# A change to a kernel

A Trainium2 kernel in raw Bass. Each change is traced through the code before it is run; then its result is given, and at the end why.

## The inputs

From the reference program:

~~~python
D_MODEL = 1024
BATCH = 1
SEQ = 256
DEPTH = 2
N_EVEN = (DEPTH + 1) // 2
N_ODD = DEPTH // 2
D_FF = 2816
NORM_EPS = 1e-6
ATTN_HEADS = 8
HEAD_DIM = 64
ATTN_WIDTH = ATTN_HEADS * HEAD_DIM
ROT_DIM = HEAD_DIM // 4
ROPE_THETA = 500000.0
MOBA_BLOCK = 256
MOBA_TOPK = 3
MOBA_Q_CHUNK = 32
LRU_WIDTH = 512
LRU_HEADS = 8
LRU_HEAD_DIM = LRU_WIDTH // LRU_HEADS
LRU_CONV = 4
LRU_C = 8.0
AB_IN = 3 * ATTN_WIDTH + 2 * LRU_WIDTH
AB_OUT = ATTN_WIDTH + LRU_WIDTH
SC_WIDTH = D_MODEL
SC_CONV = 3
D_MIX = D_MODEL
S5_WIDTH = D_MIX // 2
S5_GROUP_CH = 16
S5_GROUPS = S5_WIDTH // S5_GROUP_CH
S5_STATE = 64
S5_CHUNK = 128
GLA_WIDTH = D_MIX - S5_WIDTH
GLA_HEADS = 4
GLA_DK = GLA_WIDTH // 2
GLA_HEAD_K = GLA_DK // GLA_HEADS
GLA_HEAD_V = GLA_WIDTH // GLA_HEADS
GLA_GATE_RANK = 16
GLA_GATE_TAU = 16.0
GLA_CHUNK = 64
IN_SPLITS = (S5_WIDTH, S5_WIDTH + GLA_DK, S5_WIDTH + 2 * GLA_DK, S5_WIDTH + 2 * GLA_DK + GLA_WIDTH, S5_WIDTH + 2 * GLA_DK + 2 * GLA_WIDTH)
N_EXPERTS = 8
def setup_inputs(seed=0):
    out = dict(first_inputs(seed))
    for name, value in second_inputs(seed + 1).items():
        if name != "x":
            out[name + "_2"] = value
    return out
def setup_inputs(seed=0):
    import zlib
    import numpy as np
    out = dict(_drawn_inputs(seed))
    spreads = {}
    factors = {'lru_gate_a_b': 7.186,
     'lru_gate_x_b': 7.593,
     'mod_b_2': 3.749,
     's5_lam_re_2': 64.0,
     's5_lam_im_2': 29.344,
     's5_log_dt_2': 32.472,
     's5_b_re_2': 33.512,
     's5_b_im_2': 43.824,
     's5_c_re_2': 46.816,
     's5_c_im_2': 40.544,
     's5_b_glu_2': 51.32,
     'gla_b_alpha_2': 8.0,
     'gla_head_gain_2': 5.431,
     'moe_b_router_2': 4.804,
     'ln_ffn_b_2': 3.464}
    for name, (base, spread) in spreads.items():
        noise = np.random.default_rng([zlib.crc32(name.encode()), seed]).standard_normal(out[name].shape)
        drawn = base * np.exp(spread * noise) if base else spread * noise
        out[name] = jnp.asarray(drawn.astype(out[name].dtype))
    for name, factor in factors.items():
        out[name] = (out[name] * factor).astype(out[name].dtype)
    return out
~~~

## The kernel

This version passes the check below. Parts that the changes do not touch are left out, as marked.

~~~python
from contextlib import ExitStack
import numpy as np
import concourse.bass as bass
from concourse import mybir
F32 = mybir.dt.float32
F32R = mybir.dt.float32r
I32 = mybir.dt.int32
ALU = mybir.AluOpType
ACT = mybir.ActivationFunctionType
AX = mybir.AxisListType
P = 128
S = 256
NT = S // P
D = 1024
KD = D // P
# ... lines 16 to 19 left out
NE = 8
BLK = 1024
EPS = 1e-6
LN_EPS = 1e-5
ALPHA = 4.0 ** 0.25
# ... lines 25 to 34 stand in the diff
FSTART = [0]
for kind, n in SUBS:
    FSTART.append(FSTART[-1] + (n if kind in ("ffn", "moe") else 0))
COLS = {}
_at = 0
for name, n in [("c", KD), ("norm_pre", 6 * KD), ("conv_w", 16), ("conv_b", 4), ("ga_b", 4),
                ("gx_b", 4), ("lam", 4), ("c_conv", 3 * KD), ("mod_b", 96), ("s5_d", 8),
# ... lines 42 to 45 left out
CONST = {}
# ... lines 47 to 52 left out
class Chain:
    def __init__(self, eng, sem):
        self.eng, self.sem, self.n, self.reg = eng, sem, 0, 0
    def link(self, ins):
        self.n += 1
        ins.then_inc(self.sem, 1)
        self.eng.wait_ge(self.sem, self.reg + self.n)
def ge(eng, sm, n, dyn=0):
    if not isinstance(dyn, int):
        eng.wait_ge(sm, dyn + n)
    elif n + dyn > 0:
        eng.wait_ge(sm, n + dyn)
def program(nc, A, out):
    with ExitStack() as ctx:
        def sb(name, shape, dt=F32):
            return ctx.enter_context(nc.sbuf_tensor(name, shape, dt))
        def sem(name):
            return ctx.enter_context(nc.semaphore(name))
        raw_gu = [sb(f"raw_gu{i}", [P, 2 * BLK]) for i in range(2)]
        raw_d = [sb(f"raw_d{i}", [P, BLK]) for i in range(2)]
        wh_gu = [sb(f"wh_gu{i}", [P, 2, KD, P], F32R) for i in range(2)]
        wl_gu = [sb(f"wl_gu{i}", [P, 2, KD, P], F32R) for i in range(2)]
        wh_d = [sb(f"wh_d{i}", [P, BLK], F32R) for i in range(2)]
        wl_d = [sb(f"wl_d{i}", [P, BLK], F32R) for i in range(2)]
        X = sb("residual", [P, NT, D])
        XH, XL = sb("xT_hi", [P, KD, S], F32R), sb("xT_lo", [P, KD, S], F32R)
        MH, ML = sb("mixT_hi", [P, KD, S], F32R), sb("mixT_lo", [P, KD, S], F32R)
        ROW = sb("rows", [P, 3 * D])
        cst = sb("const", [P, NCONST])
# ... lines 82 to 88 stand in the diff
        s5i = sb("s5i", [P, 32], I32)
        wau = sb("w_alpha", [16, S])
        RW = sb("router_w", [P, KD, NE])
        scr = sb("scratch", [P, 16384])
        PA = ctx.enter_context(nc.psum_tensor("acc", [P, 4, 512], F32))
        PB = ctx.enter_context(nc.psum_tensor("work", [P, 4, 512], F32))
        def C(name, i=0, n=1):
            return col[:, COLS[name][0] + i:COLS[name][0] + i + n]
# ... lines 97 to 99 left out
        ones, eps_rms, eps_ln = (small[:, i:i + 1] for i in range(3))
        ss, rs, mu, nmu = (small[:, 8 + 2 * i:10 + 2 * i] for i in range(4))
        lru_k, lru_t = small[:, 16:20], [small[:, 20 + 4 * i:24 + 4 * i] for i in range(5)]
        c_act = small[:, 40:48]
        smax, nmax, ssum, srec = (small[:, 48 + 4 * i:52 + 4 * i] for i in range(4))
        gss, grs = small[:, 64:72], small[:, 72:80]
        rt = [small[:, 80 + 16 * i:96 + 16 * i].rearrange("p (t e) -> p t e", t=NT) for i in range(8)]
        rt1 = [small[:, 208 + 2 * i:210 + 2 * i] for i in range(6)]
        def view(at, n):
            return scr[:, at:at + n]
        XN = view(0, 2048).rearrange("p (t d) -> p t d", t=NT)
        XTF = view(2048, 2048).rearrange("p (k s) -> p k s", k=KD)
        TMP = view(2048, 2048).rearrange("p (t d) -> p t d", t=NT)
        SG = [view(4096 + 256 * i, 256) for i in range(2)]
        HF = [view(4608 + 256 * i, 256) for i in range(2)]
        ACC = view(5120, 2048).rearrange("p (t d) -> p t d", t=NT)
# ... lines 116 to 121 stand in the diff
        PR = [view(5136 + 384 * i, 384) for i in range(2)]
        PT = [view(5904 + 384 * i, 384) for i in range(2)]
        XC, RR, II, AA, TH, UU = (view(6672 + 1024 * i, 1024) for i in range(6))
        ROT = view(12816, 2048).rearrange("p (k s) -> p k s", k=8)
        LGW = ROW[:, 1024:2048].rearrange("p (g t m) -> p g t m", g=2, t=4)
        CXT = [view(256 * i, 256) for i in range(2)]
        CM = [view(512 + 258 * i, 258) for i in range(2)]
        CY = [view(1100 + 256 * i, 256) for i in range(2)]
        UT = view(0, 1024).rearrange("p (k s) -> p k s", k=4)
        QG, KG = view(1024, 512), view(1536, 512)
        AL = view(2048, 256)
        VG = view(2304, 1024).rearrange("p (t d) -> p t d", t=NT)
        GO = view(3328, 1024).rearrange("p (t d) -> p t d", t=NT)
        BT, DF, QS, KS = (view(4352 + 512 * i, 512) for i in range(4))
        MT = view(6400, 1024)
        LT = view(7424, 512)
        GJ = view(7936, 128)
        SC = ROW[:, 0:1536].rearrange("p (w h i) -> p w h i", w=3, h=4)
        OG = ROW[:, 1536:2560].rearrange("p (t d) -> p t d", t=NT)
        HG = ROW[:, 2560:3072]
        SBM = [view(1024 + 512 * i, 512).rearrange("p (c t m) -> p c t m", c=2, t=2) for i in range(2)]
        W = view(2048, 1024).rearrange("p (c t s) -> p c t s", c=2, t=2)
        PP = [view(3072 + 512 * i, 512) for i in range(4)]
        YT = view(5120, 1024).rearrange("p (k s) -> p k s", k=4)
        CRAW = view(6144, 1024).rearrange("p (c t h) -> p c t h", c=2, t=16)
        CS = ROW[:, 0:1536].rearrange("p (c t h) -> p c t h", c=3, t=16)
        GL = view(2048, 1024).rearrange("p (k s) -> p k s", k=4)
        cols_in, consts_in, x_in, router_in = (sem(n) for n in ("cols_in", "consts_in", "x_in", "router_in"))
        gain_in, lruw_in, ln_in, headgain_in, alphaw_in = (
            sem(n) for n in ("gain_in", "lruw_in", "ln_in", "headgain_in", "alphaw_in"))
        s5b_in, s5c_in = [sem(f"s5b_in{i}") for i in range(2)], sem("s5c_in")
        gu_landed = [sem(f"gu_landed{i}") for i in range(2)]
        d_landed = [sem(f"d_landed{i}") for i in range(2)]
# ... lines 155 to 163 stand in the diff
        t_evac = sem("t_evac")
        mix_h, mix_l = sem("mix_h"), sem("mix_l")
        gt_ps = sem("gt_ps")
        a = {n: sem("ab_" + n) for n in (
            "v_sb", "rot", "roped", "scores", "masked", "nmax", "exp", "probs", "pT", "pT_sb", "av",
            "conv", "gates", "sig", "la", "ea", "neg", "root", "rec", "gelu")}
        c_x, c_y = sem("c_x_copied"), sem("c_y")
        g = {n: sem("gla_" + n) for n in (
            "vg_sb", "z", "zabs", "zexp", "diff", "exp", "qks", "scores", "masked", "o", "sq",
            "root", "gout", "og", "oT")}
        s = {n: sem("s5_" + n) for n in (
            "table", "c_ready", "bu", "bu_used", "prod", "y", "ysum", "gelu", "yh", "yl", "sig", "gated")}
        logits, route_d, route_e, moe_acc, out_done = (
            sem(n) for n in ("logits", "route_d", "route_e", "moe_acc", "out_done"))
        T_OF = {"ab": 16, "mix2": 9}
        TSTART = [0]
        for kind, _ in SUBS:
            TSTART.append(TSTART[-1] + T_OF.get(kind, 0))
        MIXES = {"ab": 5, "c": 8, "mix2": 3}
# ... lines 183 to 188 stand in the diff
        def c_bank(n, i):
            return (PA if n % 2 else PB)[:, i, 0:S]
        block = ctx.enter_context(nc.Block())
        @block.sync
        def _(sp):
            sp.dma_start(col[:, :], A["cols"]).then_inc(cols_in, 16)
            sp.dma_start(cst[:, :], A["consts"]).then_inc(consts_in, 16)
            def load(n, dyn=0):
                k = n % 2
                ge(sp, gu_lo, n - 1, dyn)
# ... lines 199 to 207 stand in the diff
            if NU % 2:
                load(NU - 1)
            sp.wait_ge(x_done, len(SUBS))
            sp.dma_start(out.rearrange("(t p) d -> p t d", p=P), X[:, :, :]).then_inc(out_done, 16)
            sp.wait_ge(out_done, 16)
        @block.scalar
        def _(act):
            def hi_gu(n, dyn=0):
                k = n % 2
                act.wait_ge(gu_landed[k], dyn * 8 + 16 * (n // 2 + 1))
                ge(act, gu_used, n - 1, dyn)
                act.activation(wh_gu[k][:, :, :, :].rearrange("p a k n -> p (a k n)"), raw_gu[k][:, :],
                               ACT.Copy).then_inc(gu_hi, 1)
            def hi_d(n, dyn=0):
                k = n % 2
                act.wait_ge(d_landed[k], dyn * 8 + 16 * (n // 2 + 1))
                ge(act, d_used, n - 1, dyn)
                act.activation(wh_d[k][:, :], raw_d[k][:, :], ACT.Copy).then_inc(d_hi, 1)
            def hi(n, dyn=0):
                hi_gu(n, dyn)
                hi_d(n, dyn)
            sums = [0]
            def squares(t, src, bias=None):
                ge(act, sq_done, sums[0])
                act.activation(JUNK, src, ACT.Square, accum_out=ss[:, t:t + 1],
                               **({} if bias is None else {"bias": bias})).then_inc(sq_done, 1)
                sums[0] += 1
            def root(eps):
                act.wait_ge(sq_done, sums[0])
                act.activation(rs, ss, ACT.Sqrt, bias=eps, scale=1.0 / D).then_inc(root_done, 1)
            def pre(b):
                if b < SECOND:
                    if b == 0:
                        act.wait_ge(x_in, 16)
                        act.wait_ge(small_ready, 1)
                    else:
                        act.wait_ge(x_done, b)
                    for t in range(NT):
                        squares(t, X[:, t, :])
# ... lines 247 to 250 left out
            def post(b):
                if b < SECOND:
                    act.wait_ge(d_used, START[b + 1])
                    for t in range(NT):
                        squares(t, tile2(PA[:, 2 * t:2 * t + 2, :]))
                    root(eps_rms)
                else:
                    act.wait_ge(mean_done, b - SECOND + 1)
                    for t in range(NT):
# ... lines 260 to 272 stand in the diff
                U = START[b]
                for u in range(7):
                    hi(U + u + 1)
                for h in range(NH):
                    act.wait_ge(a["nmax"], h + 1)
                    for q, (at, n) in enumerate(((0, P), (P, S))):
                        m = 2 * (h % 2) + q
                        act.activation(PR[h % 2][:, at:at + n], PR[h % 2][:, at:at + n], ACT.Exp,
# ... lines 281 to 286 left out
                for gate, (dst, bias) in enumerate(((RR, "ga_b"), (II, "gx_b"))):
                    for t in range(4):
                        act.wait_ge(a["gates"], 4 * gate + t + 1)
                        ps = (PB if gate == 0 else PA)[:, t, 0:S]
                        act.activation(dst[:, t * S:(t + 1) * S], ps, ACT.Sigmoid, bias=C(bias, t)).then_inc(a["sig"], 1)
# ... lines 292 to 299 left out
                for u in range(7, 10):
                    hi(U + u + 1)
            def cmix(b):
                U = START[b]
                for n in range(8):
                    hi(U + n + 1)
                    act.wait_ge(d_used, U + n + 1)
# ... lines 307 to 309 left out
                for u in range(8, 11):
                    hi(U + u + 1)
            def mix2(b):
                U, n = START[b], (b - SECOND) // 2
                for u in range(6):
                    hi(U + u + 1)
# ... lines 316 to 318 left out
                act.activation(LT, LT, ACT.Ln, bias=ones).then_inc(g["zexp"], 1)
# ... lines 320 to 323 left out
                for t in range(NT):
                    for h in range(4):
                        ge(act, g["sq"], 8 * n + 4 * t + h)
# ... lines 327 to 338 left out
                hi(U + 7)
                for t in range(4):
                    act.wait_ge(gu_used if t < 2 else d_used, U + 7)
                    act.activation(GL[:, t, :], PB[:, t, 0:S], ACT.Sigmoid, bias=C("glu_b", 4 * n + t)).then_inc(s["sig"], 1)
                act.wait_ge(s["gated"], n + 1)
                mix_hi(MH[:, 0:4, :], GL)
                for u in range(7, 10):
                    hi(U + u + 1)
            def moe(b):
                act.wait_ge(route_d, 1)
                act.activation(rt1[3], rt1[2], ACT.Exp).then_inc(route_e, 1)
                with act.Fori(0, NE) as e:
                    ffn(START[b], e * NF2, NF2)
            act.wait_ge(cols_in, 16)
            act.activation(c_act, C("c", 0, KD), ACT.Silu).then_inc(c_act_done, 1)
            act.activation(s5p[:, 0, :], C("ldt", 0, 32), ACT.Exp).then_inc(par_exp, 1)
            act.activation(lru_t[0], C("lam", 0, 4), ACT.Exp, scale=-1.0).then_inc(par_exp, 1)
            act.wait_ge(par_angle, 1)
            act.activation(s5p[:, 8, :], s5p[:, 1, :], ACT.Exp).then_inc(par_trig, 1)
            act.activation(s5p[:, 9, :], s5p[:, 1, :], ACT.Tanh, scale=0.5).then_inc(par_trig, 1)
            act.activation(s5p[:, 10, :], s5p[:, 5, :], ACT.Sin).then_inc(par_trig, 1)
            act.activation(s5p[:, 11, :], s5p[:, 6, :], ACT.Sin).then_inc(par_trig, 1)
# ... lines 361 to 371 stand in the diff
                    ffn(START[b], 0, nf)
                elif kind == "ab":
                    ab(b)
                elif kind == "c":
# ... lines 376 to 382 left out
        def _(dve):
            chain = Chain(dve, dve_step)
            link = chain.link
            TT, TS, STT = dve.tensor_tensor, dve.tensor_scalar, dve.scalar_tensor_tensor
            def lo_gu(n, dyn=0):
                k = n % 2
                ge(dve, gu_hi, n + 1, dyn)
                wh, wl = (w[k][:, :, :, :].rearrange("p a k n -> p (a k n)") for w in (wh_gu, wl_gu))
                TT(wl, raw_gu[k][:, :], wh.bitcast(F32), ALU.subtract).then_inc(gu_lo, 1)
            def lo_d(n, dyn=0):
                k = n % 2
                ge(dve, d_hi, n + 1, dyn)
                TT(wl_d[k][:, :], raw_d[k][:, :], wh_d[k][:, :].bitcast(F32), ALU.subtract).then_inc(d_lo, 1)
            def lo(n, dyn=0):
                lo_gu(n, dyn)
                lo_d(n, dyn)
            def parameters():
                dve.memset(ones, 1.0)
# ... lines 401 to 411 stand in the diff
                dve.wait_ge(par_exp, 2)
                TT(q(1), re, q(0), ALU.mult)
                link(TT(q(2), im, q(0), ALU.mult))
                link(TS(s5i[:, :], q(2), 1.0 / (2 * np.pi), None, ALU.mult))
# ... lines 416 to 419 left out
                link(TS(q(5), q(4), 3.1415925, -3.1415925, ALU.min, ALU.max))
                link(STT(q(7), q(5), -1.0, q(5), ALU.mult, ALU.max))
                link(TS(lru_t[1], lru_t[0], 1.0, None, ALU.add))
                TS(q(6), q(7), -1.0, float(np.pi / 2), ALU.mult, ALU.add).then_inc(par_angle, 1)
                dve.wait_ge(par_trig, 6)
                link(STT(q(13), q(8), 1.0, q(9), ALU.add, ALU.mult))
                link(TS(q(14), q(13), 1.0, None, ALU.add))
# ... lines 427 to 439 left out
                link(TT(q(23), q(23), q(24), ALU.subtract))
# ... lines 441 to 443 left out
                link(TS(d_, w_, -1.0, None, ALU.add))
                link(TS(one_, d_, 0.0, None, ALU.is_equal))
                link(TT(d_, d_, one_, ALU.add))
                link(dve.reciprocal(d_, d_))
                link(TT(ln_, ln_, one_, ALU.add))
# ... lines 449 to 475 stand in the diff
                dve.wait_ge(root_done, roots[0])
                link(dve.reciprocal(rs, rs))
            def pre(b):
                if b < SECOND:
                    rstd()
                    for t in range(NT):
                        last = TS(XN[:, t, :], X[:, t, :], rs[:, t:t + 1], None, ALU.mult)
                    last.then_inc(xn_done, 1)
                m = 48 * ((b - SECOND) // 2) + 24 * (b % 2)
                for j in range(4):
                    dve.wait_ge(xt_ps, 4 * b + j + 1)
                    for k in (2 * j, 2 * j + 1):
                        src = PB[:, j, (k % 2) * S:(k % 2 + 1) * S]
                        if b < SECOND:
                            last = TS(XTF[:, k, :], src, C("norm_pre", 8 * b + k), None, ALU.mult)
                        else:
                            last = TS(XTF[:, k, :], src, modT[:, m + 8 + k:m + 9 + k], modT[:, m + k:m + k + 1],
                                      ALU.mult, ALU.add)
                    last.then_inc(xt_f, 1)
                for j in range(4):
                    dve.wait_ge(xt_h, 4 * b + j + 1)
                    TT(XL[:, 2 * j:2 * j + 2, :], XTF[:, 2 * j:2 * j + 2, :],
                       XH[:, 2 * j:2 * j + 2, :].bitcast(F32), ALU.subtract).then_inc(xt_l, 1)
                dve.wait_ge(xt_l, 4 * (b + 1))
            def post(b):
                if b < SECOND:
# ... lines 502 to 507 left out
                    for t in range(NT):
                        last = STT(X[:, t, :], TMP[:, t, :], 1.0 if b in (1, 4) else 0.5, X[:, t, :],
# ... lines 510 to 515 left out
                link(TS(ROW[:, 0:D], tile2(PB[:, 2:4, :]), 1.0, None, ALU.add))
                if moe_sum:
                    dve.wait_ge(moe_acc, NE + 1)
                else:
                    dve.wait_ge(d_used, START[b + 1])
# ... lines 521 to 524 left out
                for t in range(NT):
                    last = STT(TMP[:, t, :], X[:, t, :], ALPHA, TMP[:, t, :], ALU.mult, ALU.add,
                               accum_out=mu[:, t:t + 1])
                link(last)
                TS(nmu, mu, -1.0 / D, None, ALU.mult).then_inc(mean_done, 1)
                dve.wait_ge(mean_done, n + 1)
                rstd()
                for t in range(NT):
                    last = TS(X[:, t, :], TMP[:, t, :], nmu[:, t:t + 1], rs[:, t:t + 1], ALU.add, ALU.mult)
# ... lines 534 to 541 left out
            def ffn(n0, dyn, nf, f0, fdyn):
                steps, reg = chain.n, chain.reg
                with dve.Fori(0, nf // 2) as j:
                    at, chain.n, chain.reg = dyn + j * 2, steps, reg + j * 4
                    for r, n in enumerate((n0, n0 + 1)):
# ... lines 547 to 551 left out
                        TT(HL[k][:, :], HF[k], HH[k][:, :].bitcast(F32), ALU.subtract).then_inc(h_ready, 1)
# ... lines 553 to 555 left out
            def mix_lo(dst, src, hi_part):
                mixed[0] += 1
                dve.wait_ge(mix_h, mixed[0])
                TT(dst, src, hi_part.bitcast(F32), ALU.subtract).then_inc(mix_l, 1)
            def product(n, part):
                dve.wait_ge(d_used if part == 2 else gu_used, n + 1)
            def evac(b, i, copy, n, part):
                product(n, part)
                copy(PB[:, (TSTART[b] + i) % 4, 0:S]).then_inc(t_evac, 1)
            def to(dst):
                return lambda ps: dve.tensor_copy(dst, ps)
            def ab(b):
# ... lines 568 to 586 left out
                for t in range(4):
# ... lines 588 to 591 left out
                    STT(xc, LX[:, t, 4:260], C("conv_w", 12 + t), xc, ALU.mult, ALU.add).then_inc(a["conv"], 1)
                for h in range(NH):
# ... lines 594 to 601 left out
                    TS(nmax[:, m:m + 2], smax[:, m:m + 2], -1.0, None, ALU.mult).then_inc(a["nmax"], 1)
# ... lines 603 to 605 left out
                    TS(PR[k][:, P:3 * P], PR[k][:, P:3 * P], srec[:, m + 1:m + 2], None, ALU.mult).then_inc(a["probs"], 1)
# ... lines 607 to 646 left out
            def gla(b):
# ... lines 648 to 675 left out
                def masked(level, item, pair):
                    m = ident.unsqueeze(1) if level is None else masks[:, level:level + 1, :]
                    m = m.broadcast_to([P, 4, P])
                    dst = SC[:, 0:2] if item == 0 else MT.rearrange("p (w h i) -> p w h i", w=2, h=4)
# ... lines 680 to 684 left out
                for j, w in enumerate((P,) + LEVELS):
# ... lines 686 to 689 left out
                    TT(df[:, :, 1, :], bt[:, :, 1, :], ref, ALU.subtract).then_inc(g["diff"], 1)
                    TT(df[:, :, 0, :], ref, bt[:, :, 0, :], ALU.subtract).then_inc(g["diff"], 1)
# ... lines 692 to 717 left out
            def s5(b):
# ... lines 719 to 735 left out
                for r in range(8):
# ... lines 737 to 749 left out
                    for c in range(2):
                        for t in range(2):
                            at = 16 * n + 2 * r + t
                            last = dve.tensor_tensor_scan(W[:, c, t, :], s5p[:, 14, at:at + 1].broadcast_to([P, S]),
# ... lines 754 to 763 left out
                TT(XL[:, 0:4, :], YT, XH[:, 0:4, :].bitcast(F32), ALU.subtract).then_inc(s["yl"], 1)
                lo(U + 7)
# ... lines 766 to 768 left out
                for u in range(7, 10):
                    lo(U + u + 1)
            def moe(b):
# ... lines 772 to 778 left out
                def largest(m, one_hot):
                    link(dve.reduce_max(m, L, AX.X))
                    link(TT(key, L, over(m), ALU.is_equal))
                    link(TT(key, key, w8, ALU.mult))
                    link(dve.reduce_max(w2, key, AX.X))
                    link(TT(one_hot, key, over(w2), ALU.is_equal))
                largest(m1, oh1)
                link(TS(tmp, oh1, -1.0, 1.0, ALU.mult, ALU.add))
# ... lines 787 to 789 left out
                TT(d, m2, m1, ALU.subtract).then_inc(route_d, 1)
                dve.wait_ge(route_e, 1)
                link(TS(w2, ed, 1.0, None, ALU.add))
# ... lines 793 to 799 left out
                steps = chain.n
                with dve.Fori(0, NE) as e:
                    chain.n, chain.reg = steps, e * (2 * NF2)
                    ffn(START[b], e * NF2, NF2, FSTART[b], e * NF2)
                    dve.wait_ge(d_used, e * NF2 + (START[b] + NF2))
                    for t in range(NT):
                        last = STT(ACC[:, t, :], tile2(PA[:, 2 * t:2 * t + 2, :]), comb[:, t, bass.ds(e, 1)],
                                   ACC[:, t, :], ALU.mult, ALU.add)
# ... lines 808 to 819 stand in the diff
                    cmix(b)
                elif kind == "mix2":
                    gla(b)
                    s5(b)
                else:
# ... lines 825 to 827 left out
        def _(pool):
# ... lines 829 to 831 left out
            def table(n):
# ... lines 833 to 839 left out
                while w < S:
# ... lines 841 to 846 left out
                    link(TT(re1, re1, et, ALU.subtract))
# ... lines 848 to 850 left out
                    w *= 2
                    if w < S:
                        TT(t0, pw[:, 0], pw[:, 0], ALU.mult)
                        link(TT(t1, pw[:, 1], pw[:, 1], ALU.mult))
                        link(TT(pw[:, 1], pw[:, 0], pw[:, 1], ALU.mult))
# ... lines 856 to 861 stand in the diff
            for b, (kind, _) in enumerate(SUBS):
                if b < SECOND:
                    if b:
                        pool.wait_ge(x_done, b)
# ... lines 866 to 872 stand in the diff
                n = (b - SECOND) // 2
                pool.wait_ge(x_done, b)
                if kind == "mix2":
                    pool.dma_start(HG, A["head_gain"][n:n + 1, :].broadcast_to([P, 512])).then_inc(headgain_in, 16)
                    pool.dma_start(wau[:, :], A["w_alpha"][n]).then_inc(alphaw_in, 16)
# ... lines 878 to 884 left out
                    pool.dma_start(CRAW, A["s5_c"][n]).then_inc(s5c_in, 16)
                    for r in range(8):
                        if r >= 2:
                            pool.wait_ge(s["bu"], 8 * n + r - 1)
                        pool.dma_start(SBM[r % 2], A["s5_b"][n, r]).then_inc(s5b_in[r % 2], 16)
                    pool.wait_ge(s["y"], 8 * (n + 1))
                pool.dma_start(ROW[:, D:2 * D], A["ln_g"][b - SECOND:b - SECOND + 1, :].broadcast_to([P, D])).then_inc(ln_in, 16)
                pool.dma_start(ROW[:, 2 * D:3 * D], A["ln_b"][b - SECOND:b - SECOND + 1, :].broadcast_to([P, D])).then_inc(ln_in, 16)
# ... lines 893 to 895 left out
        def _(pe):
# ... lines 897 to 900 left out
            def gu_block(n, half, out_, mh, ml, ks=KD):
                k_ = n % 2
                for k in range(ks):
                    last = mm3(out_, (wh_gu[k_][:, half, k, :], wl_gu[k_][:, half, k, :]),
                               (mh[:, k, :], ml[:, k, :]), k == 0, k == ks - 1)
                return last
            def d_block(n, out_, mh, ml):
                k_ = n % 2
                wh, wl = (w[k_][:, :].rearrange("p (k n) -> p k n", k=KD) for w in (wh_d, wl_d))
                for k in range(KD):
                    last = mm3(out_, (wh[:, k, :], wl[:, k, :]), (mh[:, k, :], ml[:, k, :]), k == 0, k == KD - 1)
                return last
# ... lines 913 to 924 left out
            def pre(b):
                if b < SECOND:
                    pe.wait_ge(xn_done, b + 1)
                else:
# ... lines 929 to 935 stand in the diff
                        for t in range(NT):
                            at = (k % 2) * S + t * P
                            last = pe.transpose(PB[:, j, at:at + P], src[:, t, k * P:(k + 1) * P], ident)
                    last.then_inc(xt_ps, 1)
                pe.wait_ge(xt_l, 4 * (b + 1))
            def gate_rows(b):
                m = 48 * ((b - SECOND) // 2) + 24 * (b % 2) + 16
                for k in range(KD):
                    last = pe.matmul(PB[:, 2 + k // 4, (k % 4) * P:(k % 4 + 1) * P],
                                     modT[:, m + k:m + k + 1].broadcast_to([P, P]), ident, start=True, stop=True)
                last.then_inc(gt_ps, 1)
            def gate_up(n, dyn=0):
                ge(pe, gu_lo, n + 1, dyn)
                gu_block(n, 0, PB[:, n % 2, 0:S], XH, XL)
                gu_block(n, 1, PB[:, n % 2, S:2 * S], XH, XL).then_inc(gu_used, 1)
            def down(n, dyn, f, fdyn, start, stop):
# ... lines 952 to 957 stand in the diff
                down(n0, dyn, f0, fdyn, True, False)
                with pe.Fori(0, nf // 2 - 1) as j:
# ... lines 960 to 965 stand in the diff
                last = parts[0](n, 0)
                if parts[1]:
                    last = parts[1](n, 1)
                last.then_inc(gu_used, 1)
                pe.wait_ge(d_lo, n + 1)
                parts[2](n, 2).then_inc(d_used, 1)
            count = [0]
            def T(n, part):
# ... lines 974 to 978 left out
                return gu_block(n, part, ps, XH, XL) if part < 2 else d_block(n, ps, XH, XL)
            def wide(bank, kk):
                def block_(n, part):
                    wh, wl = (w.rearrange("p (k n) -> p k n", k=2) for w in flat(n, part))
                    for k in range(2):
                        for t in range(NT):
                            m = slice(t * P, (t + 1) * P)
# ... lines 986 to 989 left out
            def rows(k, lhs):
                return lambda n, part: row_block(n, part, lhs(k), k == 0, k == KD - 1)
            def mix(k):
                return MH[:, k, :], ML[:, k, :]
            def project(b, first):
                pe.wait_ge(mix_l, MSTART[b + 1])
                r = [rows(k, mix) for k in range(KD)]
# ... lines 997 to 999 left out
            def ab(b):
                U = START[b]
# ... lines 1002 to 1016 left out
                def scores(h):
                    if h >= 2:
                        pe.wait_ge(a["masked"], h - 1)
                    q, t = slice(64 * (h % 2), 64 * (h % 2) + 64), h // 2
# ... lines 1021 to 1060 left out
            def mix2(b):
# ... lines 1062 to 1074 left out
                def pair_scores(q, k, pair):
                    for t in range(2):
                        for h in range(4):
                            hp, tok = slice(64 * (h % 2), 64 * (h % 2) + 64), (h // 2) * S + t * P
                            at = (2 * t + h // 2) * P
# ... lines 1080 to 1084 left out
                for j in range(8):
# ... lines 1086 to 1090 left out
                    for h in range(4):
                        hp, tok = slice(64 * (h % 2), 64 * (h % 2) + 64), (h // 2) * S
                        at = (h // 2) * P
# ... lines 1094 to 1098 left out
                for h in range(4):
                    v0, v1 = (VG[:, t, h * P:(h + 1) * P] for t in range(2))
                    o = slice(h * P, (h + 1) * P)
# ... lines 1102 to 1135 left out
                def glu(j):
                    def block_(n_, part):
                        wh, wl = (w.rearrange("p (k n) -> p k n", k=4) for w in flat(n_, part))
                        for c in range(2):
                            m = slice(c * P, (c + 1) * P)
# ... lines 1141 to 1147 left out
            def moe(b):
                for t in range(NT):
                    for k in range(KD):
                        last = pe.matmul(PB[:, 2, 8 * t:8 * t + 8], XTF[:, k, t * P:(t + 1) * P], RW[:, k, :],
                                         start=k == 0, stop=k == KD - 1)
                last.then_inc(logits, 1)
# ... lines 1154 to 1172 stand in the diff
                    pe.wait_ge(router_in, 48)
                if kind == "ffn":
                    ffn(START[b], 0, nf, FSTART[b], 0)
                elif kind == "ab":
                    ab(b)
# ... lines 1178 to 1185 left out
def kernel(**inputs):
    import concourse.bacc as bacc
    from concourse.bass_utils import run_bass_kernel_spmd
    I = {k: np.asarray(v) for k, v in inputs.items()}
    w_gu = np.zeros((NU, P, 2, BLK), np.float32)
    w_d = np.zeros((NU, P, BLK), np.float32)
    def put(n, part, block):
        if part == 2:
            w_d[n] = block
        else:
            w_gu[n, :, part] = block
    def tcol(w, j):
        c = w[:, j * P:(j + 1) * P]
        if c.shape[1] < P:
            c = np.pad(c, ((0, 0), (0, P - c.shape[1])))
        return c.reshape(KD, P, P).transpose(1, 0, 2).reshape(P, BLK)
    def wide(w, i):
        return w[2 * i * P:(2 * i + 2) * P].reshape(2, P, 512).transpose(1, 0, 2).reshape(P, BLK)
    def rows(w, k):
        return w[k * P:(k + 1) * P]
    def put_ffn(n, wg, wu, wd):
        for f in range(wg.shape[1] // P):
            put(n + f, 0, tcol(wg, f))
            put(n + f, 1, tcol(wu, f))
            put(n + f, 2, rows(wd, f))
    def put_list(n, blocks):
# ... lines 1212 to 1221 stand in the diff
    v = w[:, 1024:1536]
    out3 = lambda o: [rows(o, k) for k in range(7)] + [None, rows(o, 7)]
    put_list(START[1], [tcol(w, j) for j in range(8)] + [wide(v, i) for i in range(4)]
             + [tcol(w, j) for j in range(12, 19)] + [None, tcol(w, 19)] + out3(o))
    w = I["c_w_in"][0]
    put_list(START[4], [tcol(w, 8 * i + j) for j in range(8) for i in range(3)] + out3(I["c_w_out"][0]))
    for l, b in ((0, 6), (1, 8)):
        w, glu = I["w_in_2"][l], I["s5_w_glu_2"][l]
        u, q, k, v, go, al = np.split(w, [512, 768, 1024, 1536, 2048], axis=1)
        gb = [glu[:, 256 * j:256 * j + 256].reshape(4, P, 256).transpose(1, 0, 2).reshape(P, BLK) for j in range(2)]
        put_list(START[b], [tcol(q, 0), tcol(q, 1), tcol(k, 0), tcol(k, 1), tcol(al, 0)]
                 + [wide(v, i) for i in range(4)] + [wide(go, i) for i in range(4)]
                 + [tcol(u, 0), tcol(u, 1), tcol(u, 2), None, tcol(u, 3), gb[0], None, gb[1]] + out3(I["w_out_2"][l]))
    put_ffn(START[7], I["ffn_w_gate_2"][0], I["ffn_w_up_2"][0], I["ffn_w_down_2"][0])
    for e in range(NE):
        put_ffn(START[9] + e * NF2, I["moe_w_gate_2"][0, e], I["moe_w_up_2"][0, e], I["moe_w_down_2"][0, e])
    def cols(x):
        return np.asarray(x, np.float32).reshape(-1, P).T
    parts = {
        "c": cols(I["c_2"][0]), "norm_pre": cols(I["norm_pre"]), "conv_w": cols(I["lru_conv_w"][0]),
        "conv_b": cols(I["lru_conv_b"][0]), "ga_b": cols(I["lru_gate_a_b"]), "gx_b": cols(I["lru_gate_x_b"]),
        "lam": cols(I["lru_lambda"][0]), "c_conv": cols(I["c_conv_w"][0]), "mod_b": cols(I["mod_b_2"]),
        "s5_d": cols(I["s5_d_2"]), "glu_b": cols(I["s5_b_glu_2"]), "alpha_b": cols(I["gla_b_alpha_2"]),
        "re": cols(I["s5_lam_re_2"]), "im": cols(I["s5_lam_im_2"]),
        "ldt": cols(np.repeat(I["s5_log_dt_2"].reshape(-1), 64)),
    }
    col = np.concatenate([parts[n] for n in COLS], axis=1)
    assert col.shape == (P, NCOL)
    half = 8
    inv = 500000.0 ** (-np.arange(0, 16, 2, dtype=np.float32) / np.float32(16))
    ang = np.arange(S, dtype=np.float32)[:, None] * inv.astype(np.float32)[None, :]
    cos, sin, rot = np.ones((P, S), np.float32), np.zeros((P, S), np.float32), np.zeros((P, P), np.float32)
    for base in (0, HD):
        for i in range(half):
            cos[base + i] = cos[base + half + i] = np.cos(ang[:, i])
            sin[base + i] = sin[base + half + i] = np.sin(ang[:, i])
            rot[base + half + i, base + i] = -1.0
            rot[base + i, base + half + i] = 1.0
    i, j = np.arange(P)[:, None], np.arange(P)[None, :]
    neg = np.where(j > i, np.float32(-1e30), np.float32(0))
    amask = np.concatenate([neg, np.zeros((P, P), np.float32), neg], axis=1)
    key, query = i, j
    lm = [((key // (2 * w) == query // (2 * w)) & (key % (2 * w) < w) & (query % (2 * w) >= w)) for w in LEVELS]
    tables = {"ident": np.eye(P), "amask": amask, "cos": cos, "sin": sin, "rot": rot,
              "lmask": np.concatenate(lm, axis=1)}
    consts = np.concatenate([tables[n].astype(np.float32) for n in CONST], axis=1)
    assert consts.shape == (P, NCONST)
    gates = np.zeros((P, 2, 4, P), np.float32)
    for gi, name in enumerate(("lru_gate_a_w", "lru_gate_x_w")):
        for h in range(8):
            r = slice(64 * (h % 2), 64 * (h % 2) + 64)
            gates[r, gi, h // 2, r] = I[name][0, h]
    s5_b = np.zeros((2, 8, P, 2, 2, P), np.float32)
    s5_c = np.zeros((2, P, 2, 16, 32), np.float32)
    for l in range(2):
        for c, (nb, ncm) in enumerate((("s5_b_re_2", "s5_c_re_2"), ("s5_b_im_2", "s5_c_im_2"))):
            for gr in range(32):
                st, half_ = gr // 2, gr % 2
                ch = 16 * gr % P
# ... lines 1281 to 1287 stand in the diff
        "ln_b": np.stack([I["ln_mix_b_2"], I["ln_ffn_b_2"]], 1).reshape(4, D),
        "router_w": I["moe_w_router_2"][0].reshape(KD, P, NE).transpose(1, 0, 2).copy(),
        "router_b": np.ascontiguousarray(np.broadcast_to(I["moe_b_router_2"][0], (P, 2, NE))),
        "first": np.ascontiguousarray(np.broadcast_to(np.arange(NE, 0, -1, dtype=np.float32), (P, 2, NE))),
    }
    arrays = {n: np.ascontiguousarray(x) for n, x in arrays.items()}
# ... lines 1294 to 1299 left out
    return r.results[0]["out"].reshape(1, S, D)
~~~

## The check

Each version is built for the chip and then run in the instruction-level simulator with its race detector on. The run must end, and the outputs must be finite and agree with the reference within bounds. A version can fail by a data race, a semaphore race, a deadlock, NaN or inf, wrong values, a read of memory that it has not written, or a refusal by the build. The simulator fills memory that was never written with NaN and refuses most reads of bytes that still belong to an earlier tile. The race detector takes semaphore waits and drains, with what follows from them, as order. Queue order serves between TensorE's matmuls and transposes, except in the row-tile case below; on another engine it does not order a compute instruction's write after an earlier compute instruction's read, whatever the distance. It also counts as data races, when nothing orders them, two engines on one PSUM bank and 32-partition quadrant, reads included; two matmuls from different row tiles of one tiling mode into one bank and quadrant; and two Pool instructions in which different Q7 cores both read or both write the same 16 partitions, the cores being counted from each operand's start partition. A wait on an engine's compute instruction covers its earlier compute instructions. Most reads of SBUF or PSUM bytes last written under another tensor's name are refused, padding included.

## Change 1, to the kernel above

~~~diff
--- before.py
+++ after.py
@@ -25,10 +25,9 @@
 LRU_C = 8.0
 TWO_PI = (6.28125, 0.0019350051879882812, 3.0199159819567e-07)
 LEVELS = (64, 32, 16, 8, 4, 2, 1)
-MOD_U = 32
 SUBS = [("ffn", NF1), ("ab", 10), ("ffn", NF1), ("ffn", NF1), ("c", 11), ("ffn", NF1),
         ("mix2", 10), ("ffn", NF2), ("mix2", 10), ("moe", NE * NF2)]
-START = [MOD_U]
+START = [0]
 for _, n in SUBS:
     START.append(START[-1] + n)
 NU = START[-1] + 1
@@ -82,7 +81,6 @@
         col = sb("cols", [P, NCOL])
         HH = [sb(f"h_hi{i}", [P, S], F32R) for i in range(2)]
         HL = [sb(f"h_lo{i}", [P, S], F32R) for i in range(2)]
-        CH, CL = sb("c_hi", [P, KD, 2], F32R), sb("c_lo", [P, KD, 2], F32R)
         modT = sb("modT", [P, 96])
         small = sb("small", [P, 256])
         s5p = sb("s5p", [P, 27, 32])
@@ -116,6 +114,8 @@
         JUNK = view(7168, 1024)
         E = view(8192, 8192).rearrange("p (c t s) -> p c t s", c=2, t=16)
         ET = view(5120, 2048)
+        MACC = view(8192, 4096)
+        MW = [view(12288 + 1024 * i, 1024) for i in range(3)]
         QK = view(0, 2048).rearrange("p (k s) -> p k s", k=8)
         LX = view(2048, 1040).rearrange("p (k s) -> p k s", k=4)
         LG, VA = view(3088, 1024), view(4112, 1024).rearrange("p (t d) -> p t d", t=NT)
@@ -155,9 +155,10 @@
         gu_hi, d_hi, gu_lo, d_lo = sem("gu_hi"), sem("d_hi"), sem("gu_lo"), sem("d_lo")
         gu_used, d_used = sem("gu_used"), sem("d_used")
         dve_step, pool_step = sem("dve_step"), sem("pool_step")
-        small_ready, c_act_done, c_ready = sem("small_ready"), sem("c_act_done"), sem("c_ready")
+        small_ready, c_act_done = sem("small_ready"), sem("c_act_done")
         par_exp, par_angle, par_trig, par_ready = (sem("par_" + n) for n in ("exp", "angle", "trig", "ready"))
-        mod_evac, mod_ready = sem("mod_evac"), sem("mod_ready")
+        mod_in = [sem(f"mod_in{i}") for i in range(3)]
+        mod_term, mod_sums, mod_cols, mod_ready = (sem("mod_" + n) for n in ("term", "sums", "cols", "ready"))
         silu_done, h_ready = sem("silu_done"), sem("h_ready")
         sq_done, root_done, x_done, mean_done = (sem(n) for n in ("sq_done", "root_done", "x_done", "mean_done"))
         xn_done, xt_ps, xt_f, xt_h, xt_l = (sem(n) for n in ("xn_done", "xt_ps", "xt_f", "xt_h", "xt_l"))
@@ -183,6 +184,8 @@
         MSTART = [0]
         for kind, _ in SUBS:
             MSTART.append(MSTART[-1] + MIXES.get(kind, 0))
+        MOD_AT = [0, 2, 3]
+        MOD_START = [START[b] for b in MOD_AT]
         SECOND = 6
         def tile2(x):
             return x.rearrange("p a b -> p (a b)")
@@ -199,9 +202,9 @@
                 sp.dma_start(raw_gu[k][:, :], A["w_gu"][dyn + n]).then_inc(gu_landed[k], 16)
                 ge(sp, d_lo, n - 1, dyn)
                 sp.dma_start(raw_d[k][:, :], A["w_d"][dyn + n]).then_inc(d_landed[k], 16)
+            sp.dma_start(X[:, :, :], A["x"].rearrange("(t p) d -> p t d", p=P)).then_inc(x_in, 16)
             load(0)
             load(1)
-            sp.dma_start(X[:, :, :], A["x"].rearrange("(t p) d -> p t d", p=P)).then_inc(x_in, 16)
             with sp.Fori(0, (NU - 2) // 2) as j:
                 load(2, j * 2)
                 load(3, j * 2)
@@ -260,13 +263,16 @@
                         squares(t, TMP[:, t, :], nmu[:, t:t + 1])
                     root(eps_ln)
             def ffn(n0, dyn, nf):
-                with act.Fori(0, nf // 2) as j:
-                    at = dyn + j * 2
+                def steps(at):
                     for n in (n0, n0 + 1):
                         hi_gu(n + 1, at)
-                        act.wait_ge(gu_used, at + (n + 1))
+                        ge(act, gu_used, n + 1, at)
                         act.activation(SG[n % 2], PB[:, n % 2, 0:S], ACT.Silu).then_inc(silu_done, 1)
                         hi_d(n + 1, at)
+                if n0 == 0:
+                    steps(0)
+                with act.Fori(1 if n0 == 0 else 0, nf // 2) as j:
+                    steps(dyn + j * 2)
             def mix_hi(dst, src):
                 act.activation(dst, src, ACT.Copy).then_inc(mix_h, 1)
             def ab(b):
@@ -361,11 +367,6 @@
             act.activation(s5p[:, 12, :], s5p[:, 5, :], ACT.Sin, scale=0.5).then_inc(par_trig, 1)
             act.activation(lru_t[2], lru_t[1], ACT.Ln).then_inc(par_trig, 1)
             hi(0)
-            hi(1)
-            with act.Fori(0, MOD_U // 2 - 1) as j:
-                hi(2, j * 2)
-                hi(3, j * 2)
-            hi(MOD_U)
             for b, (kind, nf) in enumerate(SUBS):
                 pre(b)
                 if kind == "ffn":
@@ -401,11 +402,6 @@
                 dve.memset(eps_rms, EPS)
                 dve.memset(eps_ln, LN_EPS).then_inc(small_ready, 1)
                 dve.wait_ge(cols_in, 16)
-                dve.wait_ge(c_act_done, 1)
-                dve.tensor_copy(CH[:, :, 0], c_act)
-                link(dve.tensor_copy(CH[:, :, 1], c_act))
-                TT(CL[:, :, 0], c_act, CH[:, :, 0].bitcast(F32), ALU.subtract).then_inc(c_ready, 1)
-                TT(CL[:, :, 1], c_act, CH[:, :, 1].bitcast(F32), ALU.subtract).then_inc(c_ready, 1)
                 def q(i):
                     return s5p[:, i, :]
                 re, im = C("re", 0, 32), C("im", 0, 32)
@@ -449,27 +445,16 @@
                 link(TT(d_, d_, ln_, ALU.mult))
                 link(TT(d_, d_, e_, ALU.mult))
                 TS(lru_k, d_, -LRU_C, None, ALU.mult).then_inc(par_ready, 1)
-            def modulation():
-                def evac(n, dyn=0):
-                    ge(dve, d_used, n + 1, dyn)
-                    src = PB[:, n % 2, 0:6].rearrange("p (j two) -> p j two", two=2)[:, :, 0]
-                    dst = modT[:, 3 * n:3 * n + 3] if isinstance(dyn, int) else modT[:, bass.ds(dyn * 3 + 3 * n, 3)]
-                    dve.tensor_copy(dst, src).then_inc(mod_evac, 1)
-                lo(0)
-                lo(1)
-                evac(0)
-                with dve.Fori(0, MOD_U // 2 - 1) as j:
-                    for n in (1, 2):
-                        lo(n + 1, j * 2)
-                        evac(n, j * 2)
-                lo(MOD_U)
-                evac(MOD_U - 1)
-                dve.wait_ge(mod_evac, MOD_U)
-                link(TT(modT[:, :], modT[:, :], C("mod_b", 0, 96), ALU.add))
-                for at in (8, 32, 56, 80):
-                    last = TS(modT[:, at:at + 8], modT[:, at:at + 8], 1.0, None, ALU.add)
-                last.then_inc(mod_ready, 1)
-                dve.wait_ge(mod_ready, 1)
+            def modulation(i):
+                v = slice(32 * i, 32 * i + 32)
+                dve.wait_ge(mod_cols, i + 1)
+                TT(modT[:, v], PB[:, 2, 0:32], C("mod_b", 32 * i, 32), ALU.add).then_inc(mod_ready, 1)
+                if i == 2:
+                    dve.wait_ge(mod_ready, 3)
+                    for at in (8, 32, 56, 80):
+                        last = TS(modT[:, at:at + 8], modT[:, at:at + 8], 1.0, None, ALU.add)
+                    last.then_inc(mod_ready, 1)
+                    dve.wait_ge(mod_ready, 4)
             roots = [0]
             def rstd():
                 roots[0] += 1
@@ -808,12 +793,14 @@
                     last.then_inc(moe_acc, 1)
                     dve.wait_ge(moe_acc, e + 2)
                 chain.n, chain.reg = steps + 2 * NF2 * NE, 0
+            lo(0)
             parameters()
-            modulation()
             for b, (kind, nf) in enumerate(SUBS):
                 pre(b)
                 if kind == "ffn":
                     ffn(START[b], 0, nf, FSTART[b], 0)
+                    if b in MOD_AT:
+                        modulation(MOD_AT.index(b))
                 elif kind == "ab":
                     ab(b)
                 elif kind == "c":
@@ -856,6 +843,28 @@
                         TT(pw[:, 0], t0, t1, ALU.subtract)
                         link(TT(pw[:, 1], pw[:, 1], pw[:, 1], ALU.add))
                 pool.memset(small[:, 6:7], 0.0).then_inc(s["table"], 1)
+            def modulation(i):
+                if i == 0:
+                    pool.wait_ge(c_act_done, 1)
+                def load(n, dyn=0):
+                    if i or n >= 3:
+                        ge(pool, mod_term, 32 * i + n - 2, dyn)
+                    pool.dma_start(MW[n % 3], A["w_mod"][dyn + (32 * i + n)]).then_inc(mod_in[n % 3], 16)
+                loads = [11, 11, 10]
+                for n in range(3):
+                    load(n)
+                for n in range(32):
+                    acc, c = MACC[:, (n // 8) * BLK:(n // 8 + 1) * BLK], c_act[:, n % 8:n % 8 + 1]
+                    pool.wait_ge(mod_in[n % 3], 16 * (loads[n % 3] * i + n // 3 + 1))
+                    if n % 8 == 0:
+                        pool.tensor_scalar(acc, MW[n % 3], c, None, ALU.mult).then_inc(mod_term, 1)
+                    else:
+                        link(pool.tensor_scalar(MW[n % 3], MW[n % 3], c, None, ALU.mult))
+                        TT(acc, acc, MW[n % 3], ALU.add).then_inc(mod_term, 1)
+                    pool.wait_ge(mod_term, 32 * i + n + 1)
+                    if n + 3 < 32:
+                        load(n + 3)
+                pool.memset(small[:, 7:8], 0.0).then_inc(mod_sums, 1)
             pool.dma_start(rt[6], A["router_b"]).then_inc(router_in, 16)
             pool.dma_start(rt[7], A["first"]).then_inc(router_in, 16)
             pool.dma_start(RW[:, :, :], A["router_w"]).then_inc(router_in, 16)
@@ -866,7 +875,9 @@
                     pool.dma_start(ROW[:, 0:D], A["norm_post"][b:b + 1, :].broadcast_to([P, D])).then_inc(gain_in, 16)
                     if b == 0:
                         pool.dma_start(LGW, A["lru_gates"]).then_inc(lruw_in, 16)
-                    if b == 2:
+                    if b in MOD_AT:
+                        modulation(MOD_AT.index(b))
+                    if b == 5:
                         pool.wait_ge(par_ready, 1)
                         table(0)
                     continue
@@ -929,7 +940,6 @@
                     pe.wait_ge(x_done, b)
                 if b == 0:
                     pe.wait_ge(consts_in, 16)
-                    pe.wait_ge(mod_evac, MOD_U)
                 src = XN if b < SECOND else X
                 for j in range(4):
                     for k in (2 * j, 2 * j + 1):
@@ -952,6 +962,11 @@
                 ge(pe, d_lo, n + 1, dyn)
                 ge(pe, h_ready, f + 1, fdyn)
                 row_block(n, 2, (HH[n % 2], HL[n % 2]), start, stop).then_inc(d_used, 1)
+            def mod_columns(i):
+                pe.wait_ge(mod_sums, i + 1)
+                for k in range(32):
+                    last = pe.matmul(PB[:, 2, k:k + 1], MACC[:, k * P:(k + 1) * P], ones, start=True, stop=True)
+                last.then_inc(mod_cols, 1)
             def ffn(n0, dyn, nf, f0, fdyn):
                 gate_up(n0, dyn)
                 gate_up(n0 + 1, dyn)
@@ -960,6 +975,8 @@
                     for r in (2, 3):
                         gate_up(n0 + r, dyn + j * 2)
                         down(n0 + r - 1, dyn + j * 2, f0 + r - 1, fdyn + j * 2, False, False)
+                if n0 in MOD_START:
+                    mod_columns(MOD_START.index(n0))
                 down(n0 + nf - 1, dyn, f0 + nf - 1, fdyn, False, True)
             def unit(n, parts):
                 pe.wait_ge(gu_lo, n + 1)
@@ -1154,19 +1171,6 @@
                 with pe.Fori(0, NE) as e:
                     pe.wait_ge(moe_acc, e + 1)
                     ffn(START[b], e * NF2, NF2, FSTART[b], e * NF2)
-            pe.wait_ge(c_ready, 2)
-            def mod_unit(n, dyn=0):
-                ge(pe, mod_evac, n - 1, dyn)
-                ge(pe, gu_lo, n + 1, dyn)
-                gu_block(n, 0, PB[:, n % 2, 0:2], CH, CL)
-                gu_block(n, 1, PB[:, n % 2, 2:4], CH, CL).then_inc(gu_used, 1)
-                ge(pe, d_lo, n + 1, dyn)
-                d_block(n, PB[:, n % 2, 4:6], CH, CL).then_inc(d_used, 1)
-            mod_unit(0)
-            mod_unit(1)
-            with pe.Fori(0, MOD_U // 2 - 1) as j:
-                mod_unit(2, j * 2)
-                mod_unit(3, j * 2)
             for b, (kind, nf) in enumerate(SUBS):
                 pre(b)
                 if b == len(SUBS) - 1:
@@ -1212,10 +1216,7 @@
         for i, blk in enumerate(blocks):
             if blk is not None:
                 put(n + i // 3, i % 3, blk)
-    for l in range(2):
-        for j in range(48):
-            i = 48 * l + j
-            put(i // 3, i % 3, tcol(I["mod_w_2"][l], j))
+    w_mod = I["mod_w_2"].reshape(2, KD, P, 6, BLK).transpose(0, 3, 1, 2, 4).reshape(96, P, BLK)
     for b, l, name in ((0, 0, "ffn1"), (2, 0, "ffn2"), (3, 1, "ffn1"), (5, 1, "ffn2")):
         put_ffn(START[b], I[name + "_w_gate"][l], I[name + "_w_up"][l], I[name + "_w_down"][l])
     w, o = I["ab_w_in"][0], I["ab_w_out"][0]
@@ -1281,7 +1282,7 @@
                 s5_b[l, st // 2, ch:ch + 16, c, st % 2, 64 * half_:64 * half_ + 64] = I[nb][l, gr].T
                 s5_c[l, 64 * half_:64 * half_ + 64, c, st, 16 * half_:16 * half_ + 16] = I[ncm][l, gr].T
     arrays = {
-        "w_gu": w_gu.reshape(NU, P, 2 * BLK), "w_d": w_d, "cols": np.ascontiguousarray(col), "consts": consts,
+        "w_gu": w_gu.reshape(NU, P, 2 * BLK), "w_d": w_d, "w_mod": w_mod, "cols": np.ascontiguousarray(col), "consts": consts,
         "x": I["x"][0], "norm_post": I["norm_post"].reshape(6, D), "lru_gates": gates,
         "head_gain": I["gla_head_gain_2"], "w_alpha": I["gla_w_alpha_up_2"], "s5_b": s5_b, "s5_c": s5_c,
         "ln_g": np.stack([I["ln_mix_g_2"], I["ln_ffn_g_2"]], 1).reshape(4, D),
~~~

### Trace

1. Hunks in order.
 - `MOD_U` goes and `START` begins at 0, so every unit number drops by 32.
 - `CH, CL` are removed.
 - `MACC` (scr 8192 to 12287) and `MW` (three slots, 12288 to 15359) are added.
 - `c_ready` and `mod_evac` go; `mod_in[3]`, `mod_term`, `mod_sums` and `mod_cols` come.
 - `MOD_AT`, `MOD_START` are added.
 - SP: the X load moves ahead of `load(0)`.
 - ACT: `ffn` peels its first trip when n0 is 0, and the preamble keeps only `hi(0)`.
 - DVE: the c_act split is removed from `parameters`, `modulation(i)` is rewritten, `lo(0)` now stands before `parameters()`, and modulation runs after the ffn of b = 0, 2, 3.
 - Pool: new `modulation(i)`; `table(0)` moves from b 2 to b 5.
 - PE: the `mod_evac` wait goes, `mod_columns` writes PB bank 2, and `mod_unit` goes.
 - Host: `w_mod` replaces the packed blocks.

2. Unit numbering. 32 is even, so n % 2 keeps its slot for every unit. `load(0)` and `load(1)` compute `gu_lo` targets of -1 and 0, which `ge` drops for ints. `hi_gu(0)` waits `gu_landed[0]` >= 16, and its `gu_used` target -1 is dropped too. In ACT's ffn at n0 = 0, `steps(0)` calls `hi_gu(1, 0)`, target 0, dropped; the loop then starts at j = 1 with at = 2, target 2. Trips are 1 + 10 = 11 for 22 units. The counts hold.

3. Modulation layout. The `w_mod` index is (6l + s)*8 + k. Trip n of round i loads 32i + n, multiplies by `c_act` column n % 8 and adds into quarter n // 8 of `MACC`. For i = 1, n = 17 the index is 49: l = 1, s = 0, k = 1, and n % 8 = 1 agrees. `mod_columns` sums 128 columns against `ones`, so PB column k is modT column 32i + k, and `C("mod_b", 32 * i, 32)` matches. Values are consistent.

4. MW slots. Is a slot refilled while still read? At n = 0 the Pool waits `mod_term` >= 1 before `load(3)`, whose own target is 3 - 2 = 1. At n = 15 it waits 16 and then `load(18)` reuses slot 0, last read by n = 15. In round 1, `load(0)` targets 30 while the last reader of slot 0 is n = 30, needing 31; the last trip of round 0 already waited 32 on that queue. `mod_in` counts: slot 0 takes n = 0..30, 11 loads; slot 1, 11; slot 2, 10, equal to `loads`. Each slot semaphore has one DMA in flight. This closes.

5. MACC reuse and scratch. PE reads `MACC` before the last `down`, whose `d_used` gates `x_done`, and Pool waits `x_done` >= 2 before round 1. The ab block's views reach 14863 and overlap `MACC`/`MW`, but round 1 starts only after x_done 2 and round 0 ends before ffn 0 does. `small[:, 7:8]` is rewritten only after PE consumed the previous `mod_sums`. Closed on the printed lines.

6. PB bank 2. During an ffn, `gate_up` writes banks 0 and 1 and `row_block`'s results are read from PA. The earlier transposes into bank 2 are consumed before `pe.wait_ge(xt_l, ...)` passes. DVE reads the columns after `mod_cols`, and the next write is the transpose of the following sub-block, gated by `xn_done`, which DVE increments later in its own program. No two engines share the bank and quadrant unordered.

7. Start-up of ACT and DVE. Removing the c_act copies takes away DVE's `wait_ge(c_act_done, 1)`; Pool now waits for it. What remains at the head of each stream?
 - ACT: `act.wait_ge(cols_in, 16)`, Silu, two Exp that raise `par_exp` to 2, then `act.wait_ge(par_angle, 1)`, then the activations raising `par_trig`, then `hi(0)`.
 - DVE: `lo(0)`, then `parameters()`.

8. `lo(0)` is `lo_gu(0)` followed by `lo_d(0)`. `lo_gu(0)` begins `ge(dve, gu_hi, n + 1, dyn)` with n = 0 and dyn = 0, so the target is 1, which is positive and is emitted as a wait for `gu_hi` >= 1. Who can raise `gu_hi`? Only `hi_gu`, by `.then_inc(gu_hi, 1)`, on ACT. ACT's first call is the `hi(0)` at the end of the preamble; the printed lines from `act.wait_ge(cols_in, 16)` down to it contain no earlier one.

9. What does ACT need to reach `hi(0)`? `par_angle` >= 1. The line raising it is `TS(q(6), q(7), -1.0, float(np.pi / 2), ...).then_inc(par_angle, 1)`, inside `parameters()` on DVE. Does DVE reach it? It sits behind the `gu_hi` wait of step 8. Before the change `parameters()` came first and `modulation()` issued `lo(0)` afterwards, so DVE gave `par_angle` before asking for `gu_hi`.

10. Could either wait be passed over? The overview page of the Trainium skill says each engine has its own instruction stream and synchronises through semaphores; a wait at the head of DVE's stream stands before all of `parameters()`, since the code sets no other queue for it. On ACT the wait likewise stands before `hi(0)`. `gu_hi` stays 0 and `par_angle` stays 0 on every schedule.

11. Effects elsewhere. `small_ready` is raised in `parameters()`, so it stays 0 as well. SP's `load(2)` waits `gu_lo` >= 1, PE waits `xn_done`, and Pool can finish `modulation(0)` but then waits `x_done` 1. Nobody outside the pair can raise either semaphore.

12. Weighing. Layout, slot counts, bank 2 and the peeled loop hold on the printed lines. The cycle is certain: DVE's `lo(0)` waits for `gu_hi` 1, ACT gives it only after `par_angle` 1, and DVE gives that only after `lo(0)`. The stop comes at start-up, before the first residual rows are normalised. The forecast is a deadlock.

Verdict before the run: it deadlocks (chance of passing: 3 in 100).

### Result

The version deadlocked.

~~~text
DeadlockException: Deadlock detected!
simulate(): machine quiescent with 20 timeline(s) still parked — deadlock:
  core 0 I-1019: parked on SemWait { wait: SyncWait { sync_type: semaphore, id: 116, ant_name: Some("gu_hi"), wait_mode: sem_ge_imm, wait_value: Some(1), wait_reg: None }, receive_overhead_ns: 7 }
  core 0 I-108: parked on SemWait { wait: SyncWait { sync_type: semaphore, id: 127, ant_name: Some("par_angle"), wait_mode: sem_ge_imm, wait_value: Some(1), wait_reg: None }, receive_overhead_ns: 8 }
[cut]
~~~

## Trying a fix

Steps 8 and 9 of the trace found this fault: DVE is the stream parked on `gu_hi` at 1, ACT the one parked on `par_angle` at 1. The rest is cut. A repair must put `parameters()` ahead of `lo(0)`; no second such pair is printed.

~~~diff
--- before.py
+++ after.py
@@ -794,6 +794,6 @@
                     dve.wait_ge(moe_acc, e + 2)
                 chain.n, chain.reg = steps + 2 * NF2 * NE, 0
+            parameters()
             lo(0)
-            parameters()
             for b, (kind, nf) in enumerate(SUBS):
                 pre(b)
~~~

DVE now raises `small_ready` and `par_angle` before it asks for `gu_hi`; ACT can finish its preamble, run `hi(0)` and release `lo(0)`. No count or space changes. The remaining risk is what the stop hid: left-out lines of DVE's `ffn` that now start from unit 0, and the new Pool rounds beside the scratch views. The printed counts and orders of both hold, so a pass is likely. Chance of passing: 85 in 100.

The patched version passed the check.

The pass confirms the cause: with `parameters()` first, the run ends and no second fault shows. The patch cures the fault and keeps the whole change, giving up only a `lo(0)` ahead of the parameter work. The sentence before the patch that a repair must put `parameters()` ahead of `lo(0)` was too strict: moving ACT's `hi(0)` before `act.wait_ge(par_angle, 1)` would also break the cycle, since `hi(0)` waits only for the DMAs of unit 0; it is untried. The forecast's worry over DVE's `ffn` rested on left-out lines. The patched version was not run on a chip.

## Why change 1 failed

The rule is that two in-order streams must not each wait for what the other issues only after its own wait. It comes from the code's waits together with the Trainium skill's overview page, by which each engine has its own instruction stream and synchronises only through semaphores. Before the change, `modulation()` issued `lo(0)` after `parameters()`. A chip would hang too, since no other instruction raises either semaphore; not run there.

The trace in hindsight. Steps 8 to 10 decided it, and they hold. Step 6 says "the next write is the transpose of the following sub-block, gated by `xn_done`, which DVE increments later"; for b = 3 the next sub-block is the "c" mix, still below `SECOND`, so the gate holds there too. Step 5 rests on left-out lines: which instructions of the ab block read the scratch views, and how Pool's round is ordered against them, is only partly printed. Step 6's statement that `row_block` results land in PA likewise rests on a left-out body. The pass of the patched version, which differs from the failing one only in the order of two lines, settles both doubts for the simulator.

To carry over. When a change moves a call earlier in one engine's stream, list every wait inside that call and check that the engine which raises it does not first wait, directly or through another engine, for something issued after the moved call.
